# A change to a kernel

A Trainium2 kernel in raw Bass. Each change is traced through the code before it is run; then its result is given, and at the end why.

## The inputs

From the reference program:

~~~python
D_MODEL = 2048
BATCH = 1
SEQ = 256
DEPTH = 1
DEC_BATCH = 8
DEC_SEQ = 8
PAST_LEN = 2048
PAGE_SIZE = 128
MIX_WIDTH = D_MODEL
POOL_WIDTH = MIX_WIDTH // 2
POOL_WINDOWS = (2, 4, 8, 16)
POOL_GROUPS = len(POOL_WINDOWS)
POOL_GROUP_DIM = POOL_WIDTH // POOL_GROUPS
POOL_CACHE = max(POOL_WINDOWS) - 1
HG_WIDTH = MIX_WIDTH - POOL_WIDTH
HG_HEAD_DIM = 128
HG_HEADS = HG_WIDTH // HG_HEAD_DIM
CHUNK = 16
D_FF = ((8 * D_MODEL // 3 + 255) // 256) * 256
IN_COLS = POOL_WIDTH + 4 * HG_WIDTH
EPS = 1e-6
kernel_name = "hybrid_pool_hgrn2_decode_step"
_drawn_inputs = setup_inputs
def setup_inputs(seed: int = 0) -> dict:
    key = jax.random.key(seed)
    ks = jax.random.split(key, 20)
    nrm = lambda k, s, sc: jax.random.normal(k, s, jnp.float32) * sc
    return {
        "x_prompt": nrm(ks[0], (BATCH, SEQ, D_MODEL), 1.0),
        "x_sample": nrm(ks[1], (DEC_BATCH, DEC_SEQ, D_MODEL), 1.0),
        "cache_pool": nrm(ks[2], (DEPTH, DEC_BATCH, POOL_CACHE, POOL_WIDTH), 1.0),
        "state_hgrn": nrm(ks[3], (DEPTH, DEC_BATCH, HG_HEADS, HG_HEAD_DIM, HG_HEAD_DIM), 0.3),
        "lb_param": nrm(ks[4], (DEPTH + 1, HG_WIDTH), 0.1),
        "norm1": 1.0 + nrm(ks[5], (DEPTH, D_MODEL), 0.02),
        "w_in": nrm(ks[6], (DEPTH, D_MODEL, IN_COLS), D_MODEL ** -0.5),
        "w_pool": nrm(ks[7], (DEPTH, POOL_GROUPS, POOL_GROUP_DIM, POOL_GROUP_DIM), POOL_GROUP_DIM ** -0.5),
        "pool_scale": 1.0 + nrm(ks[8], (DEPTH, POOL_WIDTH), 0.02),
        "hg_norm": 1.0 + nrm(ks[9], (DEPTH, HG_WIDTH), 0.02),
        "w_o": nrm(ks[10], (DEPTH, MIX_WIDTH, D_MODEL), MIX_WIDTH ** -0.5),
        "norm2": 1.0 + nrm(ks[11], (DEPTH, D_MODEL), 0.02),
        "w_gate": nrm(ks[12], (DEPTH, D_MODEL, D_FF), D_MODEL ** -0.5),
        "w_up": nrm(ks[13], (DEPTH, D_MODEL, D_FF), D_MODEL ** -0.5),
        "w_down": nrm(ks[14], (DEPTH, D_FF, D_MODEL), D_FF ** -0.5),
        "norm_f": 1.0 + nrm(ks[15], (D_MODEL,), 0.02),
    }
def setup_inputs(seed=0):
    import zlib
    import numpy as np
    out = dict(_drawn_inputs(seed))
    spreads = {}
    factors = {'pool_scale': 5.481, 'hg_norm': 7.692, 'norm2': 4.665, 'norm_f': 2.739}
    for name, (base, spread) in spreads.items():
        noise = np.random.default_rng([zlib.crc32(name.encode()), seed]).standard_normal(out[name].shape)
        drawn = base * np.exp(spread * noise) if base else spread * noise
        out[name] = __import__('jax').numpy.asarray(drawn.astype(out[name].dtype))
    for name, factor in factors.items():
        out[name] = (out[name] * factor).astype(out[name].dtype)
    return out
~~~

## The kernel

This version passes the check below. Parts that the changes do not touch are left out, as marked.

~~~python
from contextlib import ExitStack
import concourse.bass as bass
from concourse import mybir
F32 = mybir.dt.float32
F32R = mybir.dt.float32r
BF16 = mybir.dt.bfloat16
U32 = mybir.dt.uint32
ALU = mybir.AluOpType
ACT = mybir.ActivationFunctionType
MUL, ADD, SUB = ALU.mult, ALU.add, ALU.subtract
P = 128
D = 2048
KD = D // P
HD = D // 2
TP, NB, TS = 256, 8, 8
NS = NB * TS
HB, HS = NB // 2, NS // 2
N = TP + NS
CH = 128
NC = TP // CH
PW = 1024
WINDOWS = (2, 4, 8, 16)
NG = len(WINDOWS)
GC = PW // NG
CACHE = max(WINDOWS) - 1
HEADS = 8
# ... lines 27 to 32 left out
PARAMS = (("norm1", KD), ("norm2", KD), ("norm_f", KD), ("lb_param", 2 * HEADS),
          ("pool_scale", PW // P), ("hg_norm", HEADS))
C_ID = 0
C_MP = C_ID + P
C_MS = C_MP + LP * P
C_BM = C_MS + LS * (NS // 2)
C_IC = C_BM + NB // 2
# ... lines 40 to 47 stand in the diff
def constant_table(np):
    c = np.zeros((P, C_END), np.float32)
    c[:, C_ID:C_ID + P] = np.eye(P)
# ... lines 51 to 62 left out
    for g, w in enumerate(WINDOWS):
        c[:, C_IC + 16 * g:C_IC + 16 * g + 16] = 1 / np.minimum(np.arange(16) + 1, w).astype(np.float32)
    return c
def hybrid_kernel(nc, x_prompt, x_sample, cache_pool, state_hgrn, lb_param, norm1, w_in, w_pool, pool_scale,
# ... lines 67 to 72 left out
    win_v, wo_v = by_rows(w_in[0]), by_rows(w_o[0])
    wg_v, wu_v, wd_v = by_rows(w_gate[0]), by_rows(w_up[0]), by_rows(w_down[0])
    ctx = ExitStack()
    with ctx:
# ... lines 77 to 94 left out
        v_rep = keep("v_rep", [P, 6 * HS])
# ... lines 96 to 98 left out
        rbc = keep("rms_bc", [P, N])
# ... lines 100 to 119 left out
        zf, = region(early, [("zf", [P, N], F32)])
        zq, sgm, qq = region(early, [(n, [P, N], F32) for n in ("zq", "sgm", "qq")])
# ... lines 122 to 130 left out
        vv, osb, on = region(late, [(n, [P, N], F32) for n in ("vv", "osb", "on")])
        vt, kt = region(late, [("vt", [P, 3, P], F32), ("kt", [P, 2, P], F32)])
        sc, scs = region(late, [("sc", [P, NC, CH], F32), ("scs", [NS, NS], F32)])
        s0, sn = region(late, [("s0", [P, NB, P], F32), ("sn", [P, NB, P], F32)])
        k3, v3 = region(late, [("k3", [3 * HS, 2, P], F32R), ("v3", [3 * HS, 2, P], F32R)])
        vm, = region(late, [("vm", [3 * HS, 2, HB, P], F32R)])
# ... lines 137 to 143 stand in the diff
        zb, (SA, SB, SC, TV, TK, OT) = bank[:2], bank[2:]
        ident = cst[:, C_ID:C_ID + P]
        def pcol(name, i):
            at = 0
            for n, r in PARAMS:
                if n == name:
                    return par[:, bass.ds(i + at, 1)]
                at += r
        raw_loaded = [sem("raw_loaded0"), sem("raw_loaded1")]
        hi_ready, lo_ready, piece_used, unit_read = (sem(n) for n in ("hi_ready", "lo_ready", "piece_used", "unit_read"))
# ... lines 154 to 164 left out
        t_ones, tails_ready, sc_zero, acc_zero, pad_zero, cache_tr, cache_in, win_step, win_ready, fix_ready, pooled_ready = (
            sem(n) for n in ("t_ones", "tails_ready", "sc_zero", "acc_zero", "pad_zero", "cache_tr", "cache_in", "win_step", "win_ready", "fix_ready",
# ... lines 167 to 169 left out
        zf_sig, f_ready, prod_ready, zq_sig, q_ready, qr_ready, kx_ready = (
            sem(n) for n in ("zf_sig", "f_ready", "prod_ready", "zq_sig", "q_ready",
# ... lines 172 to 174 left out
        v_thrice, k_thrice, v3_lo, k3_lo = (sem(n) for n in ("v_thrice", "k_thrice", "v3_lo", "k3_lo"))
        st_mm, s1_ready, s2_ready, s2_stored, sdec_ready, sn_mm, sn_ready, sn_stored = (
            sem(n) for n in ("st_mm", "s1_ready", "s2_ready", "s2_stored", "sdec_ready", "sn_mm", "sn_ready", "sn_stored"))
        o_mm, o_read, ostat_mm, ostd, orec, odiag, obc_mm, on_ready, mh_hi_s, mh_lo_s = (
            sem(n) for n in ("o_mm", "o_read", "ostat_mm", "ostd", "orec", "odiag", "obc_mm", "on_ready", "mh_hi_s",
                             "mh_lo_s"))
        g_sig, g_act, osum, gated, gm_hi, gm_lo = (
            sem(n) for n in ("g_sig", "g_act", "osum", "gated", "gm_hi", "gm_lo"))
# ... lines 183 to 189 left out
        def after(eng, semaphore, value):
            if not isinstance(value, int) or value > 0:
                eng.wait_ge(semaphore, value)
        RMS_AT = 9
        AHEAD = 8
        def thrice(rep, src):
            return (rep[:, 0:6 * HS].rearrange("p (i c t) -> p i c t", i=2, c=3),
                    src[:, TP:N].rearrange("p (i t) -> p i t", i=2).unsqueeze(2).to_broadcast([P, 2, 3, HS]))
        HALF = ((0, 8), (8, 16))
# ... lines 199 to 211 left out
        def load_params(eng, some, signal):
            at = 0
            for name, rows in PARAMS:
                if (name, rows) in some:
                    src = param_of[name]
                    src = src.rearrange("(r p) -> r p", p=P) if name == "norm_f" else src.rearrange("l (r p) -> (l r) p", p=P)
                    eng.dma_start(prow[at:at + rows, :], src).then_inc(signal, 16)
                at += rows
        def load_x(eng, half, i):
            cols = slice(half * HD, (half + 1) * HD)
            rows, src = (P, x_prompt[0, i * P:(i + 1) * P, cols]) if i < 2 else (NS, x_sample.rearrange("b t d -> (b t) d")[:, cols])
            eng.dma_start(xt[0:rows, i, cols], src).then_inc(x_loaded[half][i], 16)
        @block.sync
        def _(sp):
            def load(n, par_, view, tiles, col):
                after(sp, lo_ready, 2 * n - 2)
                k0, nk = tiles
                sp.dma_start(raw[:, par_, 0:nk * P].rearrange("p (k c) -> p k c", c=P),
                             view[:, bass.ds(k0, nk), bass.ds(col, P)]).then_inc(raw_loaded[par_], 16)
            sp.dma_start(cst[:, C_ID:C_ID + P], consts[:, C_ID:C_ID + P]).then_inc(ident_loaded, 16)
            load_x(sp, 0, 0)
            load_x(sp, 0, 2)
            w0 = raw[:, 0, :].rearrange("p (k c) -> p k c", c=P)
            k_mid = HALF[0][1]
            sp.dma_start(w0[:, 0:k_mid, :], win_v[:, 0:k_mid, 0:P]).then_inc(w0_loaded, 16)
            for i in range(3):
                load_x(sp, 1, i)
            sp.dma_start(w0[:, k_mid:KD, :], win_v[:, k_mid:KD, 0:P]).then_inc(raw_loaded[0], 16)
            load_params(sp, PARAMS[1:], par_loaded)
            load(1, 1, win_v, (0, KD), P)
            sp.dma_start(cache_t[:, :], cache_pool[0].rearrange("b t c -> (b t) c")).then_inc(cache_loaded, 16)
            load(2, 0, win_v, (0, KD), 2 * P)
            sp.dma_start(cst[:, C_MP:C_END], consts[:, C_MP:C_END]).then_inc(masks_loaded, 16)
            sp.dma_start(wp[:, :, :, :], w_pool[0].rearrange("g (k p) d -> p g k d", p=P)).then_inc(wp_loaded, 16)
            load(3, 1, win_v, (0, KD), 3 * P)
# ... lines 247 to 260 stand in the diff
            with sp.Fori(0, BLOCKS) as b:
                with sp.Fori(0, KB) as j:
                    for k, view in enumerate((wg_v, wu_v)):
                        load(F0 + PER_BLOCK * b + 2 * j + k, k, view, (0, KD), (b * KB + j) * P)
                with sp.Fori(0, KD // 2) as j:
                    for k in range(2):
                        load(F0 + 2 * KB + PER_BLOCK * b + 2 * j + k, k, wd_v, (b * KB, KB), (2 * j + k) * P)
            for i, (t, cols) in enumerate(Y_DVE):
                dst = y_prompt[0, t * P:(t + 1) * P, cols] if t < 2 else y_sample.rearrange("b t d -> (b t) d")[:, cols]
                sp.wait_ge(y_scaled_v, i + 1)
                sp.dma_start(dst, yt[0:(P if t < 2 else NS), t, cols]).then_inc(out_done, 16)
            sp.wait_ge(s2_stored, 16 * HEADS)
            sp.wait_ge(sn_stored, 16 * HEADS)
            sp.wait_ge(out_done, 16 * (2 + len(Y_DVE) + len(Y_ACT)))
        @block.tensor
        def _(pe):
            def unit(n, par_, rhs, halves=HALF, between=(None, None), tile_wait=None,
                     after_tile=None):
                after(pe, unit_read, n - 1)
                last_k = halves[1][1] - 1
                for p, (k0, k1) in enumerate(halves):
                    pe.wait_ge(hi_ready, 2 * n + p + 1)
                    pe.wait_ge(lo_ready, 2 * n + p + 1)
                    for k in range(k0, k1):
                        if tile_wait is not None:
# ... lines 286 to 298 left out
            def a_rhs(k):
# ... lines 300 to 352 left out
            def pool_states(g):
                pe.wait_ge(tails_ready, g + 1)
                after(pe, st_copied, g)
                for c in range(2):
                    pe.transpose(TK[0:NB * CACHE, c * P:(c + 1) * P], tails[:, c, 0:NB * CACHE], ident)
                    last = pe.transpose(TK[0:CACHE, TP + c * P:TP + (c + 1) * P], tails[:, c, NB * CACHE:], ident)
                last.then_inc(st_tr, 1)
            def pool_product(g):
                pe.wait_ge(wp_loaded, 16)
                pe.wait_ge(pooled_ready, g + 1)
                for ct, bk in enumerate((SA, SB)):
                    if g >= 1:
                        pe.wait_ge(mp_lo_s, 2 * (g - 1) + ct + 1)
                    for kc in range(2):
                        last = pe.matmul(bk[:, 0:N], wp[:, g, kc, ct * P:(ct + 1) * P], pooled[:, kc, :],
                                         start=(kc == 0), stop=(kc == 1))
                    last.then_inc(pool_mm, 1)
            for g in range(NG):
                def first(g=g):
                    cache_tiles(g)
                    if g >= 1:
                        pool_states(g - 1)
                def third(g=g):
                    if g >= 1:
                        pool_product(g - 1)
                if g == 0:
                    unit(U0, 0, a_rhs, between=(None, first), tile_wait=x_tile)
                else:
                    unit(U0 + 2 * g, 0, a_rhs, between=(first, None))
# ... lines 382 to 384 left out
                unit(U0 + 2 * g + 1, 1, a_rhs, between=(None, third), after_tile=spread_rms if g == 0 else None)
            def sample_thrice(bk, rep):
                for i in range(2):
# ... lines 388 to 394 stand in the diff
                pe.transpose(TK[:, 0:P], kx[LP][:, 0:P], ident)
                pe.transpose(TK[:, P:TP], kx[LP][:, P:TP], ident)
                sample_thrice(TK, k_rep).then_inc(k_tr, 1)
                pe.wait_ge(mp_lo_s, HEADS)
                pe.wait_ge(q_ready, r + 1)
# ... lines 400 to 402 left out
                def level(bk, at, l):
                    for c in range(NC):
                        last = pe.matmul(bk[:, at + c * 64:at + c * 64 + 64].rearrange("p (m j) -> p m j", j=2 ** l),
# ... lines 406 to 416 left out
                    last = pe.matmul(SA[0:NS, N + 32 * l:N + 32 * l + 32].rearrange("p (m j) -> p m j", j=2 ** l),
                                     kx[l][:, TP:N], right_half(qr[l][:, TP:N], l), start=True, stop=True)
                last.then_inc(sc_mm, 1)
# ... lines 420 to 426 stand in the diff
                pe.transpose(TV[:, P:TP], vv[:, P:TP], ident)
                sample_thrice(TV, v_rep).then_inc(v_tr, 1)
            def rec_s0(r):
                pe.wait_ge(s0_loaded, 16 * (r + 1))
                after(pe, on_ready, r)
# ... lines 432 to 434 left out
            def rec_state(r):
                pe.wait_ge(vt_ready, r + 1)
                pe.wait_ge(kt_ready, r + 1)
                pe.wait_ge(sc_put, PUTS * r + LP - 4)
                for c in range(NC):
                    last = pe.matmul(SC[:, c * P:(c + 1) * P], kt[:, c, :], vt[:, c, :], start=True, stop=True)
                last.then_inc(st_mm, 1)
            def rec_out(r):
# ... lines 443 to 451 left out
                for i, bk in enumerate((SA, SB)):
# ... lines 453 to 455 left out
            def rec_stat(r):
                pe.wait_ge(o_read, 2 * (r + 1))
                token_stats(TV, (osq,), 1, ostat_mm)
# ... lines 459 to 483 stand in the diff
                if k >= HEADS:
                    pe.wait_ge(gm_hi, k - HEADS + 1)
                    pe.wait_ge(gm_lo, k - HEADS + 1)
            unit(O0, 0, m_rhs, tile_wait=m_tile)
            unit(O0 + 1, 1, m_rhs)
            with pe.Fori(1, KD // 2) as i:
                for k in range(2):
                    unit(O0 + 2 * i + k, k, m_rhs)
# ... lines 492 to 500 left out
            def ffn(b, first, final):
                n0 = F0 + PER_BLOCK * b
                if first:
# ... lines 504 to 506 left out
                    unit(n0, 0, a_rhs, between=(rms_second, None), tile_wait=a2_tile)
# ... lines 508 to 515 left out
                def y_tiles(j, par_):
                    def go():
# ... lines 518 to 524 left out
                unit(nd, 0, h_rhs, HALF_D, tile_wait=h_tile)
# ... lines 526 to 529 left out
                with pe.Fori(2 if final else 1, KD // 2) as j:
                    for k in range(2):
                        unit(nd + 2 * j + k, k, h_rhs, HALF_D,
                             between=(None, y_tiles(2 * j + k - 1, 1 - k) if final else None))
# ... lines 534 to 543 left out
        def _(act):
            def split_hi(n, par_, halves=HALF):
                act.wait_ge(raw_loaded[par_], 8 * (n - par_) + 16)
                for p, tiles in enumerate(halves):
                    hi_piece(n, par_, p, tiles)
# ... lines 549 to 557 left out
            def square(half, i):
                rows, at = (P if i < 2 else NS), 2 * i + half
                act.wait_ge(x_loaded[half][i], 16)
                after(act, ss_ready, 3 * half + i)
                act.activation(junk[0:rows, :], xt[0:rows, i, half * HD:(half + 1) * HD], ACT.Square,
                               accum_out=stat[0:rows, at:at + 1]).then_inc(ss_ready, 1)
# ... lines 564 to 596 left out
            def tail_copy(g):
                act.wait_ge(unit_read, U0 + 2 * g + 2)
# ... lines 599 to 610 left out
            def pool_hi(g):
                for ct, bk in enumerate((SA, SB)):
# ... lines 613 to 615 left out
            for g in range(NG):
                if g >= 1:
                    split_hi(U0 + 2 * g + 1, 1)
                    tail_copy(g - 1)
                cache_copy(g)
                if g >= 1:
                    state_copy(g - 1)
# ... lines 623 to 639 stand in the diff
                act.wait_ge(k_tr, r + 1)
                after(act, sn_mm, r)
                act.activation(kt[:, 0:2, :], TK[:, 0:TP].rearrange("p (c v) -> p c v", c=2), ACT.Copy)
                act.activation(k3[:, :, :], TK[0:3 * HS, TP:TP + 2 * P].rearrange("p (i v) -> p i v", i=2), ACT.Copy)\
                   .then_inc(kt_ready, 1)
                act.wait_ge(v_tr, r + 1)
                act.activation(vt[:, 0:2, :], TV[:, 0:TP].rearrange("p (c v) -> p c v", c=2), ACT.Copy)
                for i in range(2):
                    rows = slice(i * HS, (i + 1) * HS)
                    act.activation(vt[rows, 2, :], TV[rows, TP + i * P:TP + (i + 1) * P], ACT.Copy)
                act.activation(v3[:, :, :], TV[0:3 * HS, TP:TP + 2 * P].rearrange("p (i v) -> p i v", i=2), ACT.Copy)\
                   .then_inc(vt_ready, 1)
            def rec_squares(r):
                act.wait_ge(o_mm, r + 1)
                after(act, on_ready, r)
                act.activation(osq[:, :], OT[:, 0:N], ACT.Square).then_inc(o_read, 1)
                act.activation(osb[:, :], OT[:, 0:N], ACT.Copy).then_inc(o_read, 1)
            def load_s0(h):
                act.wait_ge(o_mm, h)
                act.wait_ge(sdec_ready, h)
                act.dma_start(s0[:, :, :], state_hgrn[0, :, bass.ds(h, 1), :, :].rearrange("b o k v -> k (b o) v"))\
                   .then_inc(s0_loaded, 16)
            def rec_stores(r):
                act.wait_ge(s2_ready, r + 1)
                act.dma_start(hgrn_prompt[0, 0, bass.ds(r, 1), :, :].rearrange("o k v -> k (o v)"), s2[:, :])\
                   .then_inc(s2_stored, 16)
                act.wait_ge(sn_ready, r + 1)
                act.dma_start(hgrn_sample[0, :, bass.ds(r, 1), :, :].rearrange("b o k v -> k (b o) v"), sn[:, :, :])\
                   .then_inc(sn_stored, 16)
            def rec_std(r):
                act.wait_ge(ostat_mm, r + 1)
                after(act, odiag, r)
                act.activation(stat[:, 6:8], TV[:, 0:2], ACT.Identity, bias=epst[:, 0:1])
                act.activation(stat[0:NS, 8:9], TV[0:NS, 2:3], ACT.Identity, bias=epst[0:NS, 0:1])
                act.activation(stat[:, 0:2], TV[:, 0:2], ACT.Sqrt, bias=epst[:, 0:1])
                act.activation(stat[0:NS, 2:3], TV[0:NS, 2:3], ACT.Sqrt, bias=epst[0:NS, 0:1]).then_inc(ostd, 1)
# ... lines 676 to 686 stand in the diff
                act.activation(bh_hi[:, h, :], go[:, :], ACT.Copy).then_inc(gm_hi, 1)
# ... lines 688 to 706 stand in the diff
            act.wait_ge(st_copied, NG)
# ... lines 708 to 734 stand in the diff
            with act.Fori(0, KD // 2) as i:
                for k in range(2):
                    split_hi(O0 + 1 + 2 * i + k, 1 - k)
                    h2_part(2 * i + k)
            def silu(n):
                act.wait_ge(unit_read, n + 1)
# ... lines 741 to 744 left out
            def ffn(b, first, final):
                n0 = F0 + PER_BLOCK * b
                def pair(j, halves):
                    split_hi(n0 + 2 * j + 1, 1)
                    silu(n0 + 2 * j)
                    split_hi(n0 + 2 * j + 2, 0, halves)
                    hidden_hi(KB * b + j, j)
                if first:
                    split_hi(n0 + 1, 1)
# ... lines 754 to 765 left out
                def y_part(j, par_):
                    act.wait_ge(unit_read, nd + j + 1)
# ... lines 768 to 819 left out
        def _(dve):
# ... lines 821 to 825 left out
            def split_lo(n, par_, halves=HALF):
                for p, tiles in enumerate(halves):
                    lo_piece(n, par_, p, tiles)
# ... lines 829 to 833 left out
            def done(n):
                dve.wait_ge(piece_used, 2 * n + 2)
            def scaled(n, par_, out):
                done(n)
                return dve.tensor_tensor(out, zb[par_][:, 0:N], rbc[:, :], MUL)
# ... lines 839 to 857 left out
            def lower_bound():
# ... lines 859 to 862 left out
                dve.tensor_scalar(lbt[:, 5, :], lbt[:, 4, :], -1.0, 1.0, MUL, ADD).then_inc(lb_ready, 1)
            for k in range(KD):
# ... lines 865 to 870 left out
                src = (x1[:, k, :], bk[:, 0:N])[k % 2]
                dve.scalar_tensor_tensor(out=a_lo[:, k, :], in0=src, scalar=pcol("norm1", k),
                                         in1=a_hi[:, k, :].bitcast(F32), op0=MUL, op1=SUB).then_inc(alo_ready, 1)
# ... lines 874 to 898 left out
            def rms_row(count):
                dve.wait_ge(rms_bcast, count)
                dve.tensor_copy(rbc[:, :], TK[:, 0:N]).then_inc(rms_ready, 1)
                dve.wait_ge(rms_ready, count)
# ... lines 903 to 911 left out
            def u_part(ft):
# ... lines 913 to 918 left out
                dve.tensor_tensor(row[:, CACHE + TP:UW].rearrange("p (b t) -> p b t", b=NB)[:, :, CACHE:CACHE + TS],
                                  zb[c][:, TP:N].rearrange("p (b t) -> p b t", b=NB),
                                  rbc[:, TP:N].rearrange("p (b t) -> p b t", b=NB), MUL).then_inc(unit_read, 1)
            def pool_means(g):
# ... lines 923 to 926 left out
                dve.tensor_tensor(pooled[:, :, 0:16], win[:, :, CACHE:CACHE + 16],
                                  cst[:, C_IC + 16 * g:C_IC + 16 * g + 16].unsqueeze(1).to_broadcast([P, 2, 16]),
                                  MUL).then_inc(fix_ready, 1)
# ... lines 930 to 939 left out
            def pool_lo(g):
                for ct, bk in enumerate((SA, SB)):
                    j = 2 * g + ct
                    dve.wait_ge(mp_hi_s, j + 1)
                    dve.scalar_tensor_tensor(out=bp_lo[:, j, :], in0=bk[:, 0:N], scalar=pcol("pool_scale", j),
                                             in1=bp_hi[:, j, :].bitcast(F32), op0=MUL, op1=SUB).then_inc(mp_lo_s, 1)
# ... lines 946 to 960 left out
            def products(h):
                dve.wait_ge(f_ready, h + 1)
                after(dve, sdec_ready, h)
                after(dve, kx_ready, (LP + 1) * h)
                for l in range(LP):
                    if l:
                        dve.wait_ge(prod_ready, LP * h + l)
                    m = (N if l < LS else TP) // 2 ** (l + 1)
                    dve.tensor_tensor(tl[l + 1][:, 0:m // 2, 1:3], prod_in(l, 1), prod_in(l, 2), MUL)\
                       .then_inc(prod_ready, 1)
            def queries(h):
                dve.wait_ge(q_ready, h + 1)
                after(dve, o_mm, h)
                dve.tensor_tensor(qr[0][:, :].rearrange("p (m a) -> p m a", a=2),
                                  qq[:, :].rearrange("p (m a) -> p m a", a=2), tl[0][:, :, 1:3], MUL)\
                   .then_inc(qr_ready, 1)
                for l in range(LP):
                    n = N if l < LS else TP
                    dve.wait_ge(qr_ready, (LP + 1) * h + l + 1)
                    dve.tensor_tensor(blocks_of(qr[l + 1], l, n), blocks_of(qr[l], l, n), times(l, n, 0), MUL)\
                       .then_inc(qr_ready, 1)
# ... lines 982 to 984 left out
            def rec_scores(r):
                puts = [PUTS * r]
                def put(out, where, src):
                    after(dve, sc_put, puts[0])
                    dve.sem_inc(put_go, 1)
                    dve.copy_predicated(out, where, src).then_inc(sc_put, 1)
# ... lines 991 to 1008 left out
            def rec_sample_lo(r):
                for rows, t3, bk, ready, signal in ((slice(2 * HS, 3 * HS), v3, TV, vt_ready, v3_lo),
                                                    (slice(HS, 2 * HS), k3, TK, kt_ready, k3_lo)):
                    dve.wait_ge(ready, r + 1)
                    split_rest(t3[rows, :, :], bk[rows, TP:TP + 2 * P].rearrange("p (i v) -> p i v", i=2),
                               t3[rows, :, :]).then_inc(signal, 1)
            def rec_state(r):
                dve.wait_ge(st_mm, r + 1)
                after(dve, s2_stored, 16 * r)
                dve.tensor_copy(s1[:, :], SC[:, 0:P]).then_inc(s1_ready, 1)
                dve.wait_ge(s1_ready, r + 1)
                dve.scalar_tensor_tensor(out=s2[:, :], in0=s1[:, :], scalar=tl[LP][:, 0, 2:3],
                                         in1=SC[:, P:2 * P], op0=MUL, op1=ADD).then_inc(s2_ready, 1)
            def rec_sample_state(r):
                dve.wait_ge(sn_mm, r + 1)
                dve.wait_ge(sdec_ready, r + 1)
                for i, bk in enumerate((SA, SB)):
                    part = sn[:, 4 * i:4 * i + 4, :]
                    last = dve.tensor_tensor(part, part, bk[:, :].rearrange("p (b v) -> p b v", v=P), ADD)
                last.then_inc(sn_ready, 1)
            def rec_rms(r):
                dve.wait_ge(ostd, r + 1)
                after(dve, obc_mm, r)
                dve.reciprocal(stat[:, 3:6], stat[:, 0:3]).then_inc(orec, 1)
                dve.wait_ge(orec, r + 1)
                newtons[0] = 4 * (r + 1)
                newton(stat[:, 3:6], stat[:, 6:9], stat[:, 9:12])
                diagonals(3, odiag)
            def rec_norm(r):
                dve.wait_ge(obc_mm, r + 1)
                after(dve, mh_hi_s, r)
                dve.scalar_tensor_tensor(out=on[:, :], in0=osb[:, :], scalar=pcol("hg_norm", r), in1=OT[:, 0:N],
                                         op0=MUL, op1=MUL).then_inc(on_ready, 1)
# ... lines 1042 to 1050 stand in the diff
                after(dve, gm_lo, h)
# ... lines 1052 to 1115 stand in the diff
                    split_lo(O0 + 1 + j, 1 - k)
                    done(O0 + j)
                    dve.tensor_tensor(x1[:, j, :], x1[:, j, :], zb[k][:, 0:N], ADD).then_inc(unit_read, 1)
                    dve.wait_ge(h2_hi, j + 1)
                    dve.scalar_tensor_tensor(out=a_lo[:, j, :], in0=x1[:, j, :], scalar=pcol("norm2", j),
                                             in1=a_hi[:, j, :].bitcast(F32), op0=MUL, op1=SUB).then_inc(h2_lo, 1)
            def ffn(b, first, final):
                n0 = F0 + PER_BLOCK * b
                def up(n, c, j):
                    scaled(n, 1, zu[:, :]).then_inc(unit_read, 1)
                    dve.wait_ge(unit_read, n + 1)
                    dve.wait_ge(gate_act, c + 1)
                    dve.tensor_tensor(hid[:, :], zu[:, :], sg[:, :], MUL).then_inc(hid_ready, 1)
                    dve.wait_ge(hid_hi, c + 1)
                    split_rest(h_lo[:, j, :], hid[:, :], h_hi[:, j, :]).then_inc(hid_lo, 1)
                def pair(j, halves):
                    n = n0 + 2 * j
                    split_lo(n + 1, 1)
                    scaled(n, 0, zg[:, :]).then_inc(unit_read, 1)
                    split_lo(n + 2, 0, halves)
                    up(n + 1, KB * b + j, j)
                if first:
# ... lines 1138 to 1145 left out
                    scaled(n0, 0, zg[:, :]).then_inc(unit_read, 1)
# ... lines 1147 to 1152 left out
                def down(j, par_):
                    done(nd + j)
                    if final:
                        after(dve, x2_acc, j - 1)
                        after(dve, x2_scaled, j - 1)
                        dve.tensor_tensor(x2[:, par_, :], x1[:, j, :], zb[par_][:, 0:N], ADD).then_inc(unit_read, 1)
                    else:
                        dve.tensor_tensor(x1[:, j, :], x1[:, j, :], zb[par_][:, 0:N], ADD).then_inc(unit_read, 1)
# ... lines 1161 to 1178 left out
            dve.wait_ge(unit_read, F0 + PER_BLOCK * BLOCKS)
            dve.wait_ge(x2_acc, KD - 1)
            dve.tensor_tensor(sq[:, :], x2[:, 1, :], x2[:, 1, :], MUL).then_inc(last_sq, 1)
# ... lines 1182 to 1193 left out
        def _(pool):
# ... lines 1195 to 1201 left out
            last.then_inc(t_ones, 1)
            steps = 0
            for g, w in enumerate(WINDOWS):
                pool.wait_ge(unit_read, U0 + 2 * g + 2)
                pool.wait_ge(cache_in, g + 1)
                after(pool, pooled_ready, g)
                src, dst, spare, first = uu[:, g % 2], wa, wb, 1
                span = 1
                while span < w:
# ... lines 1211 to 1219 left out
                    src, dst, spare, first = dst, spare, dst, first + span
            def rec_sample(r):
# ... lines 1222 to 1225 left out
                pool.tensor_tensor(sn[:, :, :].rearrange("p (m a) v -> p m a v", a=2),
                                   s0[:, :, :].rearrange("p (m a) v -> p m a v", a=2), decay, MUL).then_inc(sdec_ready, 1)
# ... lines 1228 to 1230 left out
                for i in range(2):
                    last = pool.tensor_tensor(vm[:, i, :, :], v3[:, i:i + 1, :].bitcast(F32).to_broadcast(shape),
                                              cst[0:3 * HS, C_BM:C_BM + HB].unsqueeze(2).to_broadcast(shape), MUL)
                last.then_inc(vm_ready, 1)
            def keys(h):
# ... lines 1236 to 1241 left out
                for l in range(LP):
# ... lines 1243 to 1246 left out
                    pool.tensor_tensor(blocks_of(kx[l + 1], l, n), blocks_of(kx[l], l, n), times(l, n, 2), MUL)\
                        .then_inc(kx_ready, 1)
            def query(h):
                pool.wait_ge(zq_sig, h + 1)
                pool.tensor_tensor(qq[:, :], zq[:, :], sgm[:, :], MUL).then_inc(q_ready, 1)
            def key_copies(h):
                pool.wait_ge(kx_ready, (LP + 1) * (h + 1))
                after(pool, obc_mm, h)
# ... lines 1255 to 1260 stand in the diff
                query(h)
                key_copies(h)
            pool.wait_ge(fill_done, 3)
            pool.wait_ge(masks_loaded, 16)
            keys(0)
            query(0)
            key_copies(0)
            pool.wait_ge(pooled_ready, NG)
            pool.wait_ge(st_tr, NG)
            pool.wait_ge(pool_mm, 2 * NG)
# ... lines 1271 to 1290 stand in the diff
                pool.wait_ge(unit_read, O0 + j + 1)
                pool.tensor_tensor(sq[:, :], x1[:, j, :], x1[:, j, :], MUL).then_inc(x1_sq, 1)
                pool.wait_ge(x1_sq, j + 1)
# ... lines 1294 to 1299 left out
            def x2_squares(j, k):
                pool.wait_ge(unit_read, nd + j + 1)
                pool.tensor_tensor(sq[:, :], x2[:, k, :], x2[:, k, :], MUL).then_inc(x2_sq, 1)
# ... lines 1303 to 1305 left out
            with pool.Fori(0, KD // 2 - 1) as i:
# ... lines 1307 to 1324 left out
~~~

## The check

Each version is built for the chip and then run in the instruction-level simulator with its race detector on. The run must end, and the outputs must be finite and agree with the reference within bounds. A version can fail by a data race, a semaphore race, a deadlock, NaN or inf, wrong values, a read of memory that it has not written, or a refusal by the build. The simulator fills memory that was never written with NaN and refuses most reads of bytes that still belong to an earlier tile.

## Change 1, to the kernel above

~~~diff
--- before.py
+++ after.py
@@ -40,8 +40,11 @@
 C_END = C_IC + NG * 16
 U0 = 0
 H0 = PW // P
-G0 = H0 + 3 * HEADS
-O0 = G0 + HEADS
+EARLY = 5
+W2 = H0 + 6
+W7 = W2 + 4 * EARLY
+G0 = W7 + 3
+O0 = G0 + HEADS - EARLY
 F0 = O0 + KD
 PER_BLOCK = 2 * KB + KD
 PUTS = LP + LS + 2
@@ -137,7 +140,7 @@
         s1, s2, dg = region(late, [("s1", [P, P], F32), ("s2", [P, P], F32), ("dg", [P, N], F32)])
         k_rep = dg
         osq = dg
-        go = vv
+        go = on
         late.close()
         early.close()
         bank = [ctx.enter_context(nc.psum_tensor(f"bank{i}", [P, 512], F32)) for i in range(8)]
@@ -247,14 +250,17 @@
             with sp.Fori(2, (H0 // 2)) as i:
                 for k in range(2):
                     load(2 * i + k, k, win_v, (0, KD), (2 * i + k) * P)
-            with sp.Fori(0, HEADS // 2) as i:
-                for k in range(2):
-                    for j, part in enumerate((2, 1, 3)):
-                        load(H0 + 6 * i + 3 * k + j, (3 * k + j) % 2, win_v, (0, KD),
-                             part * PW + (2 * i + k) * P)
-            with sp.Fori(0, HEADS // 2) as i:
-                for k in range(2):
-                    load(G0 + 2 * i + k, k, win_v, (0, KD), 4 * PW + (2 * i + k) * P)
+            for h in range(2):
+                for j, part in enumerate((2, 1, 3)):
+                    load(H0 + 3 * h + j, (3 * h + j) % 2, win_v, (0, KD), part * PW + h * P)
+            with sp.Fori(0, EARLY) as i:
+                load(W2 + 4 * i, 0, win_v, (0, KD), 4 * PW + i * P)
+                for j, part in enumerate((2, 1, 3)):
+                    load(W2 + 4 * i + 1 + j, 1 - j % 2, win_v, (0, KD), part * PW + (i + 2) * P)
+            for j, part in enumerate((2, 1, 3)):
+                load(W7 + j, j % 2, win_v, (0, KD), part * PW + (HEADS - 1) * P)
+            for g in range(EARLY, HEADS):
+                load(G0 + g - EARLY, 1 - (g - EARLY) % 2, win_v, (0, KD), 4 * PW + g * P)
             with sp.Fori(0, KD // 2) as i:
                 for k in range(2):
                     load(O0 + 2 * i + k, k, wo_v, (0, KD), (2 * i + k) * P)
@@ -388,7 +394,7 @@
                     last = pe.transpose(bk[0:3 * HS, TP + i * P:TP + (i + 1) * P], rep[:, i * 3 * HS:(i + 1) * 3 * HS],
                                         ident)
                 return last
-            def rec_scores(r):
+            def rec_scores(r, n):
                 pe.wait_ge(kx_ready, (LP + 1) * (r + 1))
                 pe.wait_ge(k_thrice, r + 1)
                 after(pe, k3_lo, r)
@@ -420,7 +426,7 @@
                 for l in range(4):
                     last = level(SB, l * P, l)
                 last.then_inc(sc_mm, 1)
-                pe.wait_ge(unit_read, H0 + 3 * r + 3)
+                pe.wait_ge(unit_read, n)
                 pe.wait_ge(v_thrice, r + 1)
                 after(pe, ostd, r)
                 pe.transpose(TV[:, 0:P], vv[:, 0:P], ident)
@@ -459,25 +465,25 @@
             def rec_bcast(r):
                 pe.wait_ge(odiag, r + 1)
                 to_all(OT, obc_mm)
-            def window(n, par_, r, extra=(None, None), last=False):
-                def at(f):
-                    return (lambda: f(r)) if r is not None else None
-                unit(n, par_, a_rhs, between=(at(rec_scores) if r is not None else extra[0], at(rec_state)))
-                unit(n + 1, 1 - par_, a_rhs, between=(at(rec_out), at(rec_stat)))
-                unit(n + 2, par_, a_rhs, between=(extra[1], at(rec_bcast) if not last else None))
-            window(H0, 0, None, (lambda: pool_states(NG - 1), lambda: pool_product(NG - 1)))
-            window(H0 + 3, 1, 0)
-            with pe.Fori(0, (HEADS - 2) // 2) as i:
-                window(H0 + 6 + 6 * i, 0, 2 * i + 1)
-                window(H0 + 9 + 6 * i, 1, 2 * i + 2)
-            window(G0, 0, HEADS - 1, last=True)
+            def window(n, par_, r, count):
+                unit(n, par_, a_rhs, between=(lambda: rec_scores(r, n), lambda: rec_state(r)))
+                unit(n + 1, 1 - par_, a_rhs, between=(lambda: rec_out(r), lambda: rec_stat(r)))
+                unit(n + 2, par_, a_rhs, between=(None, lambda: rec_bcast(r)))
+                if count == 4:
+                    unit(n + 3, 1 - par_, a_rhs)
+            unit(H0, 0, a_rhs, between=(lambda: pool_states(NG - 1), None))
+            unit(H0 + 1, 1, a_rhs)
+            unit(H0 + 2, 0, a_rhs, between=(lambda: pool_product(NG - 1), None))
+            window(H0 + 3, 1, 0, 3)
+            with pe.Fori(0, EARLY) as i:
+                window(W2 + 4 * i, 0, i + 1, 4)
+            window(W7, 0, HEADS - 2, 3)
             def last_bcast(k):
-                if k == 4:
+                if k == HEADS:
                     rec_bcast(HEADS - 1)
-            unit(G0 + 3, 1, a_rhs, after_tile=last_bcast)
-            with pe.Fori(0, (HEADS - 4) // 2) as i:
-                for k in range(2):
-                    unit(G0 + 4 + 2 * i + k, k, a_rhs)
+            unit(G0, 1, a_rhs, between=(lambda: rec_scores(HEADS - 1, G0), lambda: rec_state(HEADS - 1)))
+            unit(G0 + 1, 0, a_rhs, between=(lambda: rec_out(HEADS - 1), lambda: rec_stat(HEADS - 1)))
+            unit(G0 + 2, 1, a_rhs, after_tile=last_bcast)
             def m_tile(k):
                 if k == 0:
                     pe.wait_ge(mp_lo_s, HEADS)
@@ -623,17 +629,18 @@
                 split_hi(U0 + 2 * g + 2, 0)
                 if g >= 1:
                     pool_hi(g - 1)
-            def forget(h):
-                act.wait_ge(unit_read, H0 + 3 * h + 1)
+            def forget(h, n, gates=0):
+                act.wait_ge(unit_read, n + 1)
                 after(act, q_ready, h)
+                after(act, g_act, gates)
                 act.activation(sgm[:, :], zf[:, :], ACT.Sigmoid).then_inc(zf_sig, 1)
                 after(act, kx_ready, (LP + 1) * h)
                 after(act, qr_ready, (LP + 1) * h)
                 act.wait_ge(zf_sig, h + 1)
                 act.activation(tl[0][:, :, 1:3], sgm[:, :].rearrange("p (m a) -> p m a", a=2), ACT.Identity,
                                bias=lbt[:, 4, bass.ds(h, 1)], scale=lbt[:, 5, bass.ds(h, 1)]).then_inc(f_ready, 1)
-            def sigmoid_q(h):
-                act.wait_ge(unit_read, H0 + 3 * h + 2)
+            def sigmoid_q(h, n):
+                act.wait_ge(unit_read, n + 1)
                 act.wait_ge(f_ready, h + 1)
                 act.activation(sgm[:, :], zq[:, :], ACT.Sigmoid).then_inc(zq_sig, 1)
             def rec_tokens(r):
@@ -676,11 +683,9 @@
             def rec_hi(r):
                 act.wait_ge(on_ready, r + 1)
                 act.activation(bh_hi[:, r, :], on[:, :], ACT.Copy).then_inc(mh_hi_s, 1)
-            def gate(h):
-                gate_sigmoid(h)
-                gate_split(h)
-            def gate_sigmoid(h):
-                act.wait_ge(unit_read, G0 + h + 1)
+            def gate_sigmoid(h, n, head):
+                act.wait_ge(unit_read, n + 1)
+                act.wait_ge(q_ready, head + 1)
                 act.activation(sgm[:, :], zf[:, :], ACT.Sigmoid).then_inc(g_sig, 1)
             def gate_split(h):
                 act.wait_ge(gated, h + 1)
@@ -688,19 +693,30 @@
             def window(n, par_, h, r):
                 split_hi(n + 1, 1 - par_)
                 rec_tokens(r)
-                forget(h) if h is not None else gate(0)
+                forget(h, n)
                 split_hi(n + 2, par_)
                 rec_squares(r)
-                if h is not None:
-                    load_s0(r + 1)
+                load_s0(h)
                 rec_stores(r)
-                sigmoid_q(h) if h is not None else gate(1)
+                sigmoid_q(h, n + 1)
                 split_hi(n + 3, 1 - par_)
                 rec_std(r)
-                if h is None:
-                    gate(2)
-                else:
-                    rec_hi(r)
+                rec_hi(r)
+            def gate_window(n, g, h, r):
+                split_hi(n + 1, 1)
+                rec_tokens(r)
+                gate_sigmoid(g, n, r)
+                split_hi(n + 2, 0)
+                gate_split(g)
+                rec_squares(r)
+                load_s0(h)
+                rec_stores(r)
+                forget(h, n + 1, g + 1)
+                split_hi(n + 3, 1)
+                rec_std(r)
+                sigmoid_q(h, n + 2)
+                split_hi(n + 4, 0)
+                rec_hi(r)
             split_hi(H0 + 1, 1)
             tail_copy(NG - 1)
             state_copy(NG - 1)
@@ -708,27 +724,31 @@
             act.dma_start(pool_sample[0].rearrange("b t c -> (b t) c"), st_s[:, :]).then_inc(out_done, 16)
             act.dma_start(pool_prompt[0, 0], st_p[:, :]).then_inc(out_done, 16)
             act.wait_ge(t_ones, 1)
-            forget(0)
+            forget(0, H0)
             split_hi(H0 + 2, 0)
-            sigmoid_q(0)
+            sigmoid_q(0, H0 + 1)
             split_hi(H0 + 3, 1)
             pool_hi(NG - 1)
             act.wait_ge(sc_zero, 1)
             act.dma_start(s0[:, :, :], state_hgrn[0, :, 0, :, :].rearrange("b k v -> k b v")).then_inc(s0_loaded, 16)
             window(H0 + 3, 1, 1, 0)
-            with act.Fori(0, (HEADS - 2) // 2) as i:
-                window(H0 + 6 + 6 * i, 0, 2 * i + 2, 2 * i + 1)
-                window(H0 + 9 + 6 * i, 1, 2 * i + 3, 2 * i + 2)
+            with act.Fori(0, EARLY) as i:
+                gate_window(W2 + 4 * i, i, i + 2, i + 1)
+            window(W7, 0, HEADS - 1, HEADS - 2)
             act.wait_ge(out_done, 32)
-            window(G0, 0, None, HEADS - 1)
-            split_hi(G0 + 4, 0)
-            gate_sigmoid(3)
-            rec_hi(HEADS - 1)
-            gate_split(3)
-            with act.Fori(0, (HEADS - 4) // 2) as i:
-                for k in range(2):
-                    split_hi(G0 + 5 + 2 * i + k, 1 - k)
-                    gate(4 + 2 * i + k)
+            split_hi(G0 + 1, 0)
+            rec_tokens(HEADS - 1)
+            gate_sigmoid(EARLY, G0, HEADS - 1)
+            split_hi(G0 + 2, 1)
+            gate_split(EARLY)
+            rec_squares(HEADS - 1)
+            rec_stores(HEADS - 1)
+            gate_sigmoid(EARLY + 1, G0 + 1, HEADS - 1)
+            split_hi(O0, 0)
+            gate_split(EARLY + 1)
+            rec_std(HEADS - 1)
+            gate_sigmoid(EARLY + 2, G0 + 2, HEADS - 1)
+            gate_split(EARLY + 2)
             def h2_part(j):
                 act.wait_ge(unit_read, O0 + j + 1)
                 act.activation(a_hi[:, j, :], x1[:, j, :], ACT.Copy, scale=pcol("norm2", j)).then_inc(h2_hi, 1)
@@ -1042,9 +1062,6 @@
             def rec_lo(r):
                 dve.wait_ge(mh_hi_s, r + 1)
                 split_rest(bh_lo[:, r, :], on[:, :], bh_hi[:, r, :]).then_inc(mh_lo_s, 1)
-            def gate(n, par_, h):
-                gate_read(n, par_)
-                gate_apply(h)
             def gate_read(n, par_):
                 scaled(n, par_, zf[:, :]).then_inc(unit_read, 1)
             def gate_apply(h):
@@ -1052,64 +1069,84 @@
                 dve.tensor_tensor(go[:, :], bh_hi[:, h, :].bitcast(F32), bh_lo[:, h, :].bitcast(F32), ADD)\
                    .then_inc(osum, 1)
                 dve.wait_ge(osum, h + 1)
+                gate_product(h)
+            def gate_product(h):
                 dve.wait_ge(g_act, h + 1)
                 dve.tensor_tensor(go[:, :], go[:, :], zq[:, :], MUL).then_inc(gated, 1)
                 dve.wait_ge(gm_hi, h + 1)
                 split_rest(bh_lo[:, h, :], go[:, :], bh_hi[:, h, :]).then_inc(gm_lo, 1)
+            def values(n, par_):
+                done(n)
+                out, src = thrice(v_rep, zb[par_])
+                dve.tensor_tensor(out, src, thrice(v_rep, rbc)[1], MUL).then_inc(v_thrice, 1)
+                scaled(n, par_, vv[:, :]).then_inc(unit_read, 1)
             def window(n, par_, h, r):
                 split_lo(n + 1, 1 - par_)
-                if r is not None:
-                    rec_scores(r)
-                    rec_sample_lo(r)
+                rec_scores(r)
+                rec_sample_lo(r)
                 scaled(n, par_, zf[:, :]).then_inc(unit_read, 1)
-                if r is not None:
-                    rec_state(r)
-                if h is None:
-                    gate_apply(0)
+                rec_state(r)
                 split_lo(n + 2, par_)
-                if r is not None:
-                    rec_sample_state(r)
-                else:
-                    pool_means(NG - 1)
-                    dve.wait_ge(t_ones, 1)
-                if h is not None:
-                    products(h)
-                    scaled(n + 1, 1 - par_, zq[:, :]).then_inc(unit_read, 1)
-                else:
-                    gate(n + 1, 1 - par_, 1)
+                rec_sample_state(r)
+                products(h)
+                scaled(n + 1, 1 - par_, zq[:, :]).then_inc(unit_read, 1)
                 split_lo(n + 3, 1 - par_)
-                if r is not None:
-                    rec_rms(r)
-                if h is not None:
-                    queries(h)
-                if h is not None:
-                    if r is None:
-                        pool_lo(NG - 1)
-                        dve.wait_ge(sc_zero, 1)
-                    done(n + 2)
-                    out, src = thrice(v_rep, zb[par_])
-                    dve.tensor_tensor(out, src, thrice(v_rep, rbc)[1], MUL).then_inc(v_thrice, 1)
-                    scaled(n + 2, par_, vv[:, :]).then_inc(unit_read, 1)
-                else:
-                    gate(n + 2, par_, 2)
-                if h is not None and r is not None:
-                    rec_norm(r)
-                    rec_lo(r)
-            window(H0, 0, 0, None)
+                rec_rms(r)
+                queries(h)
+                values(n + 2, par_)
+                rec_norm(r)
+                rec_lo(r)
+            def gate_window(n, g, h, r):
+                split_lo(n + 1, 1)
+                rec_scores(r)
+                rec_sample_lo(r)
+                gate_read(n, 0)
+                rec_state(r)
+                split_lo(n + 2, 0)
+                gate_apply(g)
+                rec_sample_state(r)
+                scaled(n + 1, 1, zf[:, :]).then_inc(unit_read, 1)
+                split_lo(n + 3, 1)
+                products(h)
+                rec_rms(r)
+                scaled(n + 2, 0, zq[:, :]).then_inc(unit_read, 1)
+                split_lo(n + 4, 0)
+                queries(h)
+                rec_norm(r)
+                rec_lo(r)
+                values(n + 3, 1)
+            split_lo(H0 + 1, 1)
+            scaled(H0, 0, zf[:, :]).then_inc(unit_read, 1)
+            split_lo(H0 + 2, 0)
+            pool_means(NG - 1)
+            dve.wait_ge(t_ones, 1)
+            products(0)
+            scaled(H0 + 1, 1, zq[:, :]).then_inc(unit_read, 1)
+            split_lo(H0 + 3, 1)
+            queries(0)
+            pool_lo(NG - 1)
+            dve.wait_ge(sc_zero, 1)
+            values(H0 + 2, 0)
             window(H0 + 3, 1, 1, 0)
-            with dve.Fori(0, (HEADS - 2) // 2) as i:
-                window(H0 + 6 + 6 * i, 0, 2 * i + 2, 2 * i + 1)
-                window(H0 + 9 + 6 * i, 1, 2 * i + 3, 2 * i + 2)
-            window(G0, 0, None, HEADS - 1)
-            split_lo(G0 + 4, 0)
-            gate_read(G0 + 3, 1)
+            with dve.Fori(0, EARLY) as i:
+                gate_window(W2 + 4 * i, i, i + 2, i + 1)
+            window(W7, 0, HEADS - 1, HEADS - 2)
+            split_lo(G0 + 1, 0)
+            rec_scores(HEADS - 1)
+            rec_sample_lo(HEADS - 1)
+            gate_read(G0, 1)
+            rec_state(HEADS - 1)
+            split_lo(G0 + 2, 1)
+            gate_apply(EARLY)
+            rec_sample_state(HEADS - 1)
+            gate_read(G0 + 1, 0)
+            split_lo(O0, 0)
+            gate_apply(EARLY + 1)
+            rec_rms(HEADS - 1)
+            gate_read(G0 + 2, 1)
             rec_norm(HEADS - 1)
-            rec_lo(HEADS - 1)
-            gate_apply(3)
-            with dve.Fori(0, (HEADS - 4) // 2) as i:
-                for k in range(2):
-                    split_lo(G0 + 5 + 2 * i + k, 1 - k)
-                    gate(G0 + 4 + 2 * i + k, k, 4 + 2 * i + k)
+            dve.wait_ge(on_ready, HEADS)
+            gate_product(HEADS - 1)
             with dve.Fori(0, KD // 2) as i:
                 for k in range(2):
                     j = 2 * i + k
@@ -1255,6 +1292,9 @@
                 out, src = thrice(k_rep, kx[LS])
                 one = ones[:, 0:2].unsqueeze(2).unsqueeze(3).to_broadcast([P, 2, 3, HS])
                 pool.tensor_tensor(out, src, one, MUL).then_inc(k_thrice, 1)
+            def gate(h):
+                pool.wait_ge(g_sig, h + 1)
+                pool.tensor_tensor(zq[:, :], zf[:, :], sgm[:, :], MUL).then_inc(g_act, 1)
             def window(h, r):
                 rec_sample(r)
                 keys(h)
@@ -1271,20 +1311,18 @@
             pool.memset(sc[:, :, :], 0.0)
             pool.memset(scs[:, :], 0.0).then_inc(sc_zero, 1)
             window(1, 0)
-            with pool.Fori(0, (HEADS - 2) // 2) as i:
-                window(2 * i + 2, 2 * i + 1)
-                window(2 * i + 3, 2 * i + 2)
+            with pool.Fori(0, EARLY) as i:
+                rec_sample(i + 1)
+                gate(i)
+                keys(i + 2)
+                query(i + 2)
+                key_copies(i + 2)
+            window(HEADS - 1, HEADS - 2)
             rec_sample(HEADS - 1)
-            def gate(h):
-                pool.wait_ge(g_sig, h + 1)
-                pool.tensor_tensor(zq[:, :], zf[:, :], sgm[:, :], MUL).then_inc(g_act, 1)
-            for h in range(2):
+            for h in range(EARLY, HEADS):
                 gate(h)
-            with pool.Fori(0, (HEADS - 2) // 2) as i:
-                for k in range(2):
-                    gate(2 + 2 * i + k)
             pool.wait_ge(gm_lo, HEADS)
-            pool.wait_ge(mh_lo_s, HEADS)
+            pool.wait_ge(mh_lo_s, HEADS - 1)
             pool.memset(acc[:, :], 0.0).then_inc(acc_zero, 1)
             pool.wait_ge(acc_zero, 1)
             with pool.Fori(0, KD) as j:
~~~

### Trace

1. Hunks in order.
 - Constants: `W2 = 14`, `W7 = 34`, `G0 = 37`, `O0 = 40` (was also 40).
 - `go` moves from `vv` to `on`.
 - SP: loads reordered so that gates 0..4 sit among heads 2..6, with gates 5..7 at the end.
 - PE: `rec_scores` takes `n`; a window may have a fourth unit; the last broadcast moves to k == 8 of unit 39.
 - ACT: `forget`, `sigmoid_q` and `gate_sigmoid` take units and new waits (`g_act`, `q_ready`); `gate_window` is new; `rec_hi(7)` is gone.
 - DVE: `gate_product`, `values` and `gate_window` are new; `rec_lo(7)` is gone; head 7 gates `on` directly.
 - Pool: `gate` sits between `rec_sample` and `keys`; the final `mh_lo_s` wait becomes 7.

2. Unit numbers and parity. Heads 0 and 1 use 8..10 and 11..13. Trip i=0 uses 14 (gate 0) and 15, 16, 17 (head 2). Trip 2 uses 22 and 23..25 (head 4). Trip 4 uses 30 and 31..33 (head 6). Head 7 uses 34..36; gates 5, 6, 7 use 37, 38, 39.
 SP parities: `W2 + 4*i` gets 0, `1 - j % 2` gives 1, 0, 1, W7 gives 0, 1, 0, and the tail gives 1, 0, 1. All equal n mod 2, so `8 * (n - par_) + 16` counts the right loads. The column arguments give gate i, head i+2, head 7 and gates 5..7.

3. Is every unit split once? ACT: the 0..3 window at 11 splits 12, 13, 14. Trip 0 splits 15..18, trip 4 splits 31..34, W7 splits 35, 36, 37, and the tail splits 38, 39, 40. The O loop starts at 41. DVE has the same list with the same buffers. `unit_read` rises once per unit: trip 0 by `gate_read(14)`, `zf` at 15, `zq` at 16, `values` at 17, in order. The DVE head-0 prologue reproduces the old `window(H0, 0, 0, None)` call by call.

4. Value transpose. `pe.wait_ge(unit_read, n)` needs head r's v unit to be n-1: n=11 gives unit 10 (r=0), n=14 gives 13 (r=1), n=18 gives 17 (r=2), n=34 gives 33 (r=6), n=37 gives 36 (r=7). All match. Part of PE's `rec_scores` is left out, so a local rebinding of `n` there cannot be excluded.

5. `zf` now serves a gate and a forget input in one window. Can `scaled(n + 1, 1, zf)` overwrite it while Pool's `gate` or ACT's sigmoid reads it? `gate_apply(g)` comes first and reaches `dve.wait_ge(g_act, h + 1)`; Pool raised that after `g_sig`, so both readers are finished. In the other direction, `gate_read(n)` follows the previous `products`, whose `f_ready` wait covers the earlier sigmoid.

6. `sgm`. The gate sigmoid in trip i would spoil head i+1's query unless ordered: `act.wait_ge(q_ready, head + 1)` with head = i+1 waits for i+2, which is that query. Next, `forget(i+2, n+1, i+1)` waits `g_act` ≥ i+1 before rewriting it. In the tail, `gate_sigmoid(6)` has no `g_act` wait, but `gate_split(5)` waited `gated` 6, which DVE raises after `g_act` 6. `gate_sigmoid(7)` follows `gate_split(6)` in the same manner.

7. `zq`. Pool writes it in `gate(i)` after `query(i+1)`, and ACT's read of it ended with `zq_sig`. DVE's `scaled(n + 2, 0, zq)` follows `gate_apply`, which waited `g_act`, then `gm_hi` after its own multiply. In the tail, Pool's `gate(6)` must not overtake `gate_product(5)`: `g_sig` 7 follows ACT's wait on `gated` 6. `gate(7)` is held by `gated` 7 likewise.

8. `on` as `go`. In trip 0, `gate_apply(0)` overwrites `on` left by `rec_norm(0)`. ACT's copy out is complete because `rec_lo(0)` waited `mh_hi_s` 1. Later `rec_norm(1)` rewrites `on`; ACT's `gate_split(0)` read ended at `gm_hi` 1, awaited in `gate_product`. The same chain serves trip 4 and the tail, with `gm_hi` 7 before `rec_norm(7)`. `vv` is no longer borrowed, so head r's values survive.

9. Same-engine read after write: `gate_apply(i)` reads `bh_lo[:, i]`, written by DVE's `rec_lo(i)` at the end of the previous window, and DVE has no wait on `mh_lo_s`. The Trainium skill ("VectorE: DVE Perf Modes") warns that back-to-back DVE operations may read stale data, while a semaphore or an intervening operation removes it. Between the two stand `split_lo` and `rec_scores(i+1)`. Its `put` waits on `sc_put` of an earlier copy, itself later than `rec_lo(i)` in DVE's FIFO, so a later completion has been awaited. For gate 6 the write is in W7 and the puts of head 7 intervene. For head 7, `dve.wait_ge(on_ready, HEADS)` guards the direct read.

10. Removed signals. `mh_hi_s` and `mh_lo_s` now end at 7. `rec_norm(7)` waits `mh_hi_s` 7, Pool waits `mh_lo_s` 7, and PE's visible `m_tile` uses `gm_hi` and `gm_lo`, which reach 8. `bh_hi[:, 7]` is first written by `gate_split(7)` and `bh_lo[:, 7]` by the split in `gate_product(7)`, before any use. No printed wait asks for 8.

11. Cycle in the gate window? Trip 0, n=14, r=1. ACT: split 15, tokens, gate sigmoid needs `unit_read` 15. DVE gives it after `rec_sample_lo(1)`, which needs only those tokens. ACT then splits 16 before it waits for `gated`, and DVE's `split_lo(16)` needs exactly that. Pool finishes `rec_sample(1)`, whose printed work needs nothing from the gate, and does `gate(0)`. ACT's squares feed PE's `rec_stat`; the stores need `sn_ready`, raised before `scaled(15)`. `forget` needs `unit_read` 16, also available. ACT splits 17 and does `rec_std`, DVE does `rec_rms`, PE broadcasts, ACT splits 18 and runs `rec_hi`, and DVE runs `rec_lo` and `values(17)`. Pool's `key_copies(2)` needs `obc_mm` 2, from this window's `rec_bcast(1)`. No loop appears.

12. Tail: PE stops in unit 39 at k=8, inside the second half, for `odiag` 8. DVE reaches `rec_rms(7)` after `split_lo(40)` and `gate_apply(6)`; both concern units up to 38. The load of 40 waits `lo_ready` 78, units through 38. `rec_std(7)` follows `gate_split(6)`, which is fed. `gate_read(39)` comes after `rec_rms(7)`, so PE is released first.

13. Remaining memory. `tl[LP]` is read by `rec_state(r)` before `products(h)`, and `sdec_ready` covers Pool. `v_rep` and `vv` are rewritten after `vt_ready`, hence after PE's transposes. `load_s0(h)` with h = r+1 is the old request. Pool's `acc` memset follows `gm_lo` 8; what shares bytes with `acc` is left out. No new operand lies in PSUM for Pool: `gate` reads `zf` and `sgm` in SBUF.

14. Weighing: no fault is found in the printed lines. The riskiest new access is `gate_apply` writing `on` in the middle of the recurrence, closed against ACT's reads by `rec_lo`'s `mh_hi_s` wait before it and the `gm_hi` wait after it. The `zf` reuse is closed by `g_act`. What remains is in unprinted lines: PE's score body and the aliasing of late buffers. The forecast is a pass.

Verdict before the run: it passes the check (chance of passing: 87 in 100).

### Result

The version passed the check. It also gave the right result on a Trainium2 chip.

## Why change 1 passed

A near version failed with a data race:

~~~text
RaceCondition: Single-core race (core 0)
READ(mh_lo) without proper synchronization with prior op WRITE(mh_lo) which is DVE instruction #571, but this READ is only synchronized with DVE instructions through #570.
Prior Instruction I-5758 : DVE TensorTensor wait:S[mh_hi_s]>=8 out=[dt.float32r@mh_lo_set+2240:[[2560, 128], [1, 320]]] in=[dt.float32@on_set:[[320, 128], [1, 320]], dt.float32@mh_hi_set+2240:[[2560, 128], [1, 320]]] op=AluOpType.subtract  update:S[mh_lo_s]++1
[cut]
~~~

From that version to this one:

~~~diff
--- before.py
+++ after.py
@@ -749,5 +749,4 @@
             rec_std(HEADS - 1)
             gate_sigmoid(EARLY + 2, G0 + 2, HEADS - 1)
-            rec_hi(HEADS - 1)
             gate_split(EARLY + 2)
             def h2_part(j):
@@ -1071,4 +1070,6 @@
                    .then_inc(osum, 1)
                 dve.wait_ge(osum, h + 1)
+                gate_product(h)
+            def gate_product(h):
                 dve.wait_ge(g_act, h + 1)
                 dve.tensor_tensor(go[:, :], go[:, :], zq[:, :], MUL).then_inc(gated, 1)
@@ -1145,6 +1146,6 @@
             gate_read(G0 + 2, 1)
             rec_norm(HEADS - 1)
-            rec_lo(HEADS - 1)
-            gate_apply(EARLY + 2)
+            dve.wait_ge(on_ready, HEADS)
+            gate_product(HEADS - 1)
             with dve.Fori(0, KD // 2) as i:
                 for k in range(2):
@@ -1322,5 +1323,5 @@
                 gate(h)
             pool.wait_ge(gm_lo, HEADS)
-            pool.wait_ge(mh_lo_s, HEADS)
+            pool.wait_ge(mh_lo_s, HEADS - 1)
             pool.memset(acc[:, :], 0.0).then_inc(acc_zero, 1)
             pool.wait_ge(acc_zero, 1)
~~~

The easiest place to break is DVE's tail. Head 7's norm is made there and gated at once, with no window between.

The near version ran `rec_lo(HEADS - 1)` and then `gate_apply(EARLY + 2)`, which begins by adding `bh_hi[:, 7]` and `bh_lo[:, 7]`. Its message names the write: I-5758, a subtract that waits for `mh_hi_s` >= 8, at offset 2240 = 7 × 320, raising `mh_lo_s`. It is DVE instruction #571, and the read was synchronized only through #570. The reader is cut off, but is likely that add, since no DVE wait on `mh_lo_s` precedes it.

This version removes that write and that read. `rec_norm` leaves the value in `on`, which is also `go`; `dve.wait_ge(on_ready, HEADS)` orders the write, and `gate_product(HEADS - 1)` multiplies in place. ACT's `rec_hi(HEADS - 1)` goes too, and Pool's wait drops to `HEADS - 1`, the count now reached.

Heads 0 to 6 still read `bh_lo`, but the following window's `put` waits on `sc_put` from copies issued after `rec_lo`.

The rule, from the message and from the Trainium skill ("VectorE: DVE Perf Modes"): a same-engine read after write on DVE needs a completion wait or an explicit drain, though the page adds that an intervening DVE op also removes the stale read.

The trace in hindsight. The forecast was right. Step 9 decided it: it set the same-engine read of `bh_lo` against the waits and found `dve.wait_ge(on_ready, HEADS)` for head 7. Step 14 ranked the mid-recurrence write of `on` as riskiest, while the near run failed in DVE's tail, at a read of `bh_lo[:, 7]` that this version no longer makes; step 9 closed the read of `on` that replaces it.

Step 12 is false in "both concern units up to 38": `split_lo(O0, 0)` splits unit 40, whose load waits for `lo_ready` 78.

Steps 4 and 13 left unprinted lines open, namely PE's score body and the bytes shared with `acc`. The pass shows no fault there in the simulator, and the chip result was right.

To carry over. When a software pipeline is reordered so that a DVE result is consumed in its last, unpadded stage, check that a DVE wait on that result's own semaphore, on a later DVE completion, or on a signal that another engine raised after waiting for that result (as `gm_hi` after `gated`), or an explicit drain, stands before the read.
